# FFN up-projection: inputs normalised once into fresh high/low tiles, in-place Strassen-style input combinations, new set of seven-product chunks

A Trainium2 kernel in Tile, reviewed for correctness before it was run.

## The reference

~~~python
import math
import jax, jax.numpy as jnp
from jax import lax
import numpy as np
D_MODEL = 1024
BATCH = 1
SEQ = 512
DEPTH = 2
N_MIXERS = 2
N_GLA_LAYERS = (DEPTH + 1) // 2
N_ATTN_LAYERS = DEPTH // 2
GRID_W = 64
GLA_HEADS = 4
GLA_KEY_DIM = D_MODEL // 2
GLA_VAL_DIM = D_MODEL
GLA_DK = GLA_KEY_DIM // GLA_HEADS
GLA_DV = GLA_VAL_DIM // GLA_HEADS
GLA_GATE_RANK = 16
GLA_GATE_NORMALIZER = 16.0
GLA_CHUNK = 64
GLA_IN_DIM = 2 * GLA_KEY_DIM + 2 * GLA_VAL_DIM + 2 * GLA_GATE_RANK
ATTN_HEAD_DIM = 128
ATTN_Q_HEADS = D_MODEL // ATTN_HEAD_DIM
ATTN_KV_HEADS = 2
ATTN_GROUP = ATTN_Q_HEADS // ATTN_KV_HEADS
ATTN_QKV_DIM = (ATTN_Q_HEADS + 2 * ATTN_KV_HEADS) * ATTN_HEAD_DIM
QUERY_BLOCK = 128
ROPE_THETA = 10000.0
ROPE_PAIRS_PER_AXIS = ATTN_HEAD_DIM // 4
D_FF = 2816
CONV_WIDTH = 3
NORM_EPS = 1e-6
kernel_name = 'hybrid_gla_gqa2drope_convffn_encoder'
def rmsnorm(x, w):
    xf = x.astype(jnp.float32)
    y = xf * lax.rsqrt(jnp.mean(xf * xf, axis=-1, keepdims=True) + NORM_EPS)
    return (y * w.astype(jnp.float32)).astype(x.dtype)
def gla_chunked(q, k, v, log_a, strict):
    B, H, S, dk = q.shape
    dv = v.shape[-1]
    n = S // GLA_CHUNK
    c = lambda t: t.reshape(B, H, n, GLA_CHUNK, t.shape[-1])
    q, k, v, log_a = c(q), c(k), c(v), c(log_a)
    b = jnp.cumsum(log_a, axis=3)
    b_end = b[:, :, :, -1:, :]
    q_dec = q * jnp.exp(b)
    k_inv = k * jnp.exp(-b)
    mask = jnp.tril(jnp.ones((GLA_CHUNK, GLA_CHUNK), dtype=bool), k=-1 if strict else 0)
    att = jnp.where(mask, jnp.einsum('bhncd,bhnsd->bhncs', q_dec, k_inv), 0.0)
    o_intra = jnp.einsum('bhncs,bhnsv->bhncv', att, v)
    kv_chunk = jnp.einsum('bhncd,bhncv->bhndv', k * jnp.exp(b_end - b), v)
    decay_chunk = jnp.exp(b_end[:, :, :, 0, :])
    def step(state, inp):
        d, kv_c = inp
        return d[..., None] * state + kv_c, state
    _, s_prev = lax.scan(step, jnp.zeros((B, H, dk, dv), jnp.float32),
                         (jnp.moveaxis(decay_chunk, 2, 0), jnp.moveaxis(kv_chunk, 2, 0)))
    s_prev = jnp.moveaxis(s_prev, 0, 2)
    o_inter = jnp.einsum('bhncd,bhndv->bhncv', q_dec, s_prev)
    return (o_intra + o_inter).reshape(B, H, S, dv)
def gla_mixer(h, w_in, w_gate_up_f, b_gate_f, w_gate_up_b, b_gate_b, norm_w, w_out):
    B, S, _ = h.shape
    f32 = jnp.float32
    proj = h @ w_in
    q, k, v, g, r = jnp.split(
        proj, [GLA_KEY_DIM, 2 * GLA_KEY_DIM, 2 * GLA_KEY_DIM + GLA_VAL_DIM,
               2 * GLA_KEY_DIM + 2 * GLA_VAL_DIM], axis=-1)
    r_f, r_b = jnp.split(r, 2, axis=-1)
    def heads(t, d):
        return t.reshape(B, S, GLA_HEADS, d).transpose(0, 2, 1, 3).astype(f32)
    def log_decay(r_dir, w_up, b_up):
        logits = (r_dir @ w_up + b_up).astype(f32)
        return heads(jax.nn.log_sigmoid(logits) / GLA_GATE_NORMALIZER, GLA_DK)
    q = heads(q, GLA_DK) * (GLA_DK ** -0.5)
    k = heads(k, GLA_DK)
    v = heads(v, GLA_DV)
    la_f = log_decay(r_f, w_gate_up_f, b_gate_f)
    la_b = log_decay(r_b, w_gate_up_b, b_gate_b)
    flip = lambda t: jnp.flip(t, axis=2)
    o_f = gla_chunked(q, k, v, la_f, strict=False)
    o_b = flip(gla_chunked(flip(q), flip(k), flip(v), flip(la_b), strict=True))
    o = (o_f + o_b).transpose(0, 2, 1, 3)
    o = rmsnorm(o, norm_w) * jax.nn.silu(g.astype(f32).reshape(B, S, GLA_HEADS, GLA_DV))
    return o.reshape(B, S, GLA_VAL_DIM).astype(h.dtype) @ w_out
def apply_rope(x, cos, sin):
    half = x.shape[-1] // 2
    x1, x2 = x[..., :half], x[..., half:]
    return jnp.concatenate([x1 * cos - x2 * sin, x1 * sin + x2 * cos], axis=-1)
def attn_mixer(h, w_qkv, q_norm, k_norm, w_out, cos, sin):
    B, S, _ = h.shape
    proj = h @ w_qkv
    q, k, v = jnp.split(proj, [ATTN_Q_HEADS * ATTN_HEAD_DIM,
                               (ATTN_Q_HEADS + ATTN_KV_HEADS) * ATTN_HEAD_DIM], axis=-1)
    q = q.reshape(B, S, ATTN_Q_HEADS, ATTN_HEAD_DIM)
    k = k.reshape(B, S, ATTN_KV_HEADS, ATTN_HEAD_DIM)
    v = v.reshape(B, S, ATTN_KV_HEADS, ATTN_HEAD_DIM)
    q = apply_rope(rmsnorm(q, q_norm).astype(jnp.float32), cos, sin).astype(h.dtype)
    k = apply_rope(rmsnorm(k, k_norm).astype(jnp.float32), cos, sin).astype(h.dtype)
    n_blk = S // QUERY_BLOCK
    qb = q.reshape(B, S, ATTN_KV_HEADS, ATTN_GROUP, ATTN_HEAD_DIM).transpose(0, 2, 3, 1, 4)
    qb = qb.reshape(B, ATTN_KV_HEADS, ATTN_GROUP, n_blk, QUERY_BLOCK, ATTN_HEAD_DIM)
    qb = qb.transpose(3, 0, 1, 2, 4, 5)
    k = k.transpose(0, 2, 1, 3)
    v = v.transpose(0, 2, 1, 3)
    scale = ATTN_HEAD_DIM ** -0.5
    def block(q_blk):
        s = jnp.einsum('bkgqd,bksd->bkgqs', q_blk, k).astype(jnp.float32) * scale
        p = jax.nn.softmax(s, axis=-1).astype(v.dtype)
        return jnp.einsum('bkgqs,bksd->bkgqd', p, v)
    o = lax.map(block, qb)
    o = o.transpose(1, 0, 4, 2, 3, 5).reshape(B, S, ATTN_Q_HEADS * ATTN_HEAD_DIM)
    return o @ w_out
def conv_ffn(h, w_up, w_conv, b_conv, w_down):
    u = h @ w_up
    u = lax.conv_general_dilated(
        u, w_conv[:, None, :], window_strides=(1,), padding=[(1, 1)],
        dimension_numbers=('NWC', 'WIO', 'NWC'), feature_group_count=u.shape[-1]) + b_conv
    val, gate = jnp.split(u, 2, axis=-1)
    return (jax.nn.silu(gate) * val) @ w_down
def setup_inputs(seed: int = 0) -> dict:
    key = jax.random.key(seed)
    ks = jax.random.split(key, 20)
    nrm = lambda k, shape, s: jax.random.normal(k, shape, jnp.float32) * s
    NG, NA = N_GLA_LAYERS, N_ATTN_LAYERS
    return {
        'x': nrm(ks[0], (BATCH, SEQ, D_MODEL), 1.0),
        'norm_mix': 1.0 + nrm(ks[1], (DEPTH, D_MODEL), 0.01),
        'norm_ffn': 1.0 + nrm(ks[2], (DEPTH, D_MODEL), 0.01),
        'gla_w_in': nrm(ks[3], (NG, D_MODEL, GLA_IN_DIM), D_MODEL ** -0.5),
        'gla_w_gate_up_f': nrm(ks[4], (NG, GLA_GATE_RANK, GLA_KEY_DIM), GLA_GATE_RANK ** -0.5),
        'gla_b_gate_f': nrm(ks[5], (NG, GLA_KEY_DIM), 0.1),
        'gla_w_gate_up_b': nrm(ks[6], (NG, GLA_GATE_RANK, GLA_KEY_DIM), GLA_GATE_RANK ** -0.5),
        'gla_b_gate_b': nrm(ks[7], (NG, GLA_KEY_DIM), 0.1),
        'gla_norm': 1.0 + nrm(ks[8], (NG, GLA_DV), 0.01),
        'gla_w_out': nrm(ks[9], (NG, GLA_VAL_DIM, D_MODEL), GLA_VAL_DIM ** -0.5),
        'attn_w_qkv': nrm(ks[10], (NA, D_MODEL, ATTN_QKV_DIM), D_MODEL ** -0.5),
        'attn_q_norm': 1.0 + nrm(ks[11], (NA, ATTN_HEAD_DIM), 0.01),
        'attn_k_norm': 1.0 + nrm(ks[12], (NA, ATTN_HEAD_DIM), 0.01),
        'attn_w_out': nrm(ks[13], (NA, ATTN_Q_HEADS * ATTN_HEAD_DIM, D_MODEL),
                          (ATTN_Q_HEADS * ATTN_HEAD_DIM) ** -0.5),
        'ffn_w_up': nrm(ks[14], (DEPTH, D_MODEL, 2 * D_FF), D_MODEL ** -0.5),
        'ffn_w_conv': nrm(ks[15], (DEPTH, CONV_WIDTH, 2 * D_FF), CONV_WIDTH ** -0.5),
        'ffn_b_conv': nrm(ks[16], (DEPTH, 2 * D_FF), 0.01),
        'ffn_w_down': nrm(ks[17], (DEPTH, D_FF, D_MODEL), D_FF ** -0.5),
    }
def reference(x, norm_mix, norm_ffn, gla_w_in, gla_w_gate_up_f, gla_b_gate_f,
              gla_w_gate_up_b, gla_b_gate_b, gla_norm, gla_w_out,
              attn_w_qkv, attn_q_norm, attn_k_norm, attn_w_out,
              ffn_w_up, ffn_w_conv, ffn_b_conv, ffn_w_down):
    S = x.shape[1]
    rows = S // GRID_W
    f32 = jnp.float32
    row_idx = jnp.repeat(jnp.arange(rows, dtype=f32), GRID_W)
    col_idx = jnp.tile(jnp.arange(GRID_W, dtype=f32), rows)
    inv_freq = ROPE_THETA ** (-jnp.arange(ROPE_PAIRS_PER_AXIS, dtype=f32) / ROPE_PAIRS_PER_AXIS)
    ang = jnp.concatenate([row_idx[:, None] * inv_freq, col_idx[:, None] * inv_freq], axis=-1)
    cos = jnp.cos(ang)[None, :, None, :]
    sin = jnp.sin(ang)[None, :, None, :]
    for i in range(DEPTH):
        h = rmsnorm(x, norm_mix[i])
        j = i // N_MIXERS
        if i % N_MIXERS == 0:
            x = x + gla_mixer(h, gla_w_in[j], gla_w_gate_up_f[j], gla_b_gate_f[j],
                              gla_w_gate_up_b[j], gla_b_gate_b[j], gla_norm[j], gla_w_out[j])
        else:
            x = x + attn_mixer(h, attn_w_qkv[j], attn_q_norm[j], attn_k_norm[j],
                               attn_w_out[j], cos, sin)
        x = x + conv_ffn(rmsnorm(x, norm_ffn[i]), ffn_w_up[i], ffn_w_conv[i],
                         ffn_b_conv[i], ffn_w_down[i])
    return x
_drawn_inputs = setup_inputs
def setup_inputs(seed=0):
    import zlib
    import numpy as np
    out = dict(_drawn_inputs(seed))
    spreads = {}
    factors = {'norm_mix': 4.313,
     'norm_ffn': 5.795,
     'gla_b_gate_f': 2.853,
     'gla_b_gate_b': 2.903,
     'gla_norm': 8.0,
     'attn_q_norm': 38.552,
     'attn_k_norm': 45.035,
     'ffn_b_conv': 16.48}
    for name, (base, spread) in spreads.items():
        noise = np.random.default_rng([zlib.crc32(name.encode()), seed]).standard_normal(out[name].shape)
        drawn = base * np.exp(spread * noise) if base else spread * noise
        out[name] = __import__('jax').numpy.asarray(drawn.astype(out[name].dtype))
    for name, factor in factors.items():
        out[name] = (out[name] * factor).astype(out[name].dtype)
    return out
~~~

## The kernel before

This version passed the check below.

Parts that the change does not touch are left out, as marked.

~~~python
import collections
from contextlib import ExitStack
import concourse.bass as bass
from concourse import mybir
from concourse._compat import with_exitstack
from concourse.masks import make_identity, make_lower_triangular
F32 = mybir.dt.float32
F32R = mybir.dt.float32r
U8 = mybir.dt.uint8
AF = mybir.ActivationFunctionType
ALU = mybir.AluOpType
P = 128
S = 512
D = 1024
KC = D // P
NT = S // P
EPS = 1e-6
GH, DK, DV = 4, 128, 256
CHUNK = 64
QH, HD = 8, 128
DFF = 2816
FC = DFF // P
SEG_BANKS = (("acc", "acc", "pt", "pt"), ("s", "s", "acc", "acc"), ("acc", "pt", "pt", "s"), ("s", "acc", "acc", "acc"))
GATE_STEPS, GATE_LAG = (1, 3, 5, 7, 10, 12, 15, 17), 2
LAGS = (5, 6)
Q_STEPS = {1: (0, (4,) * 4), 2: (4, (3, 3, 2, 2, 2, 2, 2)), 3: (11, (2,) * 8)}
Q_READY = {1: (4, (3, 3, 2, 1, 1, 0, 1)), 2: (11, (3, 2, 2, 1, 1, 1, 0, 1)), 3: (19, (3, 2, 2, 1, 1, 1, 0, 1))}
O_STEPS = (20, 22, 24, 27, 30, 33, 34, 34, 35, 35, 36, 37)
NQ, NPART = 4, 2
PLAIN = ([(c, k) for c in range(4) for k in range(16, 20)] + [(c, k) for c in range(4) for k in (20, 21)]
         + [(c, k) for c in range(4, 8) for k in range(16, 22)])
DOWN_AFTER = {9: 0, 17: 1}
SEVEN = (5, 7, 10, 11, 13, 14, 18, 19, 20, 21)
UPA = 3
PA = 4
BYD = 5
LOADS = 3
NR, NH, NL = 4, 4, 4
PC_NORM = 0
PC_BG = PC_NORM + 32
PC_QK = PC_BG + 8
PC_GN = PC_QK + 4
PC_N = PC_GN + 2
@with_exitstack
def hybrid_encoder_kernel(
    ctx: ExitStack,
    tc,
    xT: bass.AP,
    par: bass.AP,
    conv: bass.AP,
    w_gate: bass.AP,
    rope: bass.AP,
    scan_mask: bass.AP,
    w_vg: bass.AP,
    w_r: bass.AP,
    w_kq: bass.AP,
    w_gout: bass.AP,
    w_akq: bass.AP,
    w_av: bass.AP,
    w_aout: bass.AP,
    w_up: bass.AP,
    w_down: bass.AP,
    out: bass.AP,
):
# ... lines 65 to 67 left out
    cp = ctx.enter_context(tc.tile_pool(name="cp", bufs=1))
    sp = ctx.enter_context(tc.tile_pool(name="sp", bufs=1))
    pp = ctx.enter_context(tc.tile_pool(name="pp", bufs=1, space=bass.MemoryType.PSUM))
# ... lines 71 to 74 left out
    PS = {"acc": 3, "s": 2, "pt": 2, "po": 1}
    def bank(tag, n):
        return pp.tile([P, S], F32, tag=tag, bufs=PS[tag], name=nm(n))
    def pair(tag, bufs, dt, n):
        return sp.tile([P, 2 * S], dt, tag=tag, bufs=bufs, name=nm(n))
    def big(dt, n):
        return pair("g", 22, dt, n)
    def tmp(tag, n, w=S):
        return sp.tile([P, w], F32, tag=tag, bufs={"u": 4, "t": 6, "sq": 3}[tag], name=nm(n))
    def tiny(w, n, tag="tiny"):
        return sp.tile([P, 8], F32, tag=tag, bufs={"tiny": 36, "tiny2": 4}[tag], name=nm(n))[:, :w]
    x = [cp.tile([P, S], F32, name=f"x{c}") for c in range(KC)]
    prm = cp.tile([P, PC_N], F32, name="prm")
    class Weights:
        def __init__(self):
            self.todo, self.made, self.by_dma, self.pending = [], {}, [], []
            self.sums, self.last, self.fine = set(), None, []
            self.loaded, self.strip = {}, {}
# ... lines 93 to 98 left out
        def fetch(self, src, i, h):
            key = (id(src), i, h)
            if key in self.loaded:
                return self.loaded.pop(key)
            t = pair("raw", NR, F32, "raw")
            n = 2 if any(src is a and i < m for a, m in self.fine) else 1
            for q in range(n):
# ... lines 106 to 117 left out
        def make(self, key):
# ... lines 119 to 123 left out
            r = self.loaded.pop((id(src), i, h))
            hi, lo = self.two()
            if any(src is a and i < n for a, n in self.by_dma):
                self.low_dma(hi, lo, r)
            else:
                self.split(hi, lo, r, 2 if src is w_vg and i < 2 else 1, src is w_vg and i == 0 and h == 0)
            self.made[id(src), i, h] = (hi, lo)
        def two(self):
            return pair("wh", NH, F32R, "wh"), pair("wl", NL, F32R, "wl")
        def low_dma(self, hi, lo, r):
            act.activation(hi, r, AF.Copy)
            act.activation(lo, r, AF.Copy, scale=-1.0)
            self.pending.append((lo, r))
        def summed(self, src, i, h):
            t1, t3 = self.strip[id(src), i][:2]
            a21, a11, a12, a22 = t1[:, :S], t1[:, S:], t3[:, :S], t3[:, S:]
            if h == 0:
                r = tmp("t", "sum")
                with tc.issue_after(self.last.ins) if self.last else ExitStack():
                    dve.tensor_tensor(r, a21, a11, ALU.add)
                    dve.tensor_tensor(a21, a21, a22, ALU.add)
                hi, lo = self.two()
                for sl, y in ((slice(0, S), r), (slice(S, 2 * S), a11)):
                    act.activation(hi[:, sl], y, AF.Copy)
                    dve.tensor_tensor(lo[:, sl], y, hi[:, sl].bitcast(F32), ALU.subtract)
                return hi, lo
            if h == 1:
                dve.tensor_tensor(a11, a21, a11, ALU.add)
                hi, lo = self.two()
                self.split(hi, lo, t1)
                return hi, lo
            if h == 2:
                hi, lo = self.two()
                self.low_dma(hi, lo, t3)
                return hi, lo
            r = tmp("sq", "sum4")
            dve.tensor_tensor(r, a11, a12, ALU.add)
            hi, lo = (sp.tile([P, S], F32R, tag="sq", bufs=3, name=nm(n)) for n in ("wh4", "wl4"))
            act.activation(hi, r, AF.Copy)
            self.last = dve.tensor_tensor(lo, r, hi.bitcast(F32), ALU.subtract)
            return hi, lo
        def flush(self):
            for lo, r in self.pending:
                pool.dma_start(lo.bitcast(F32), r, accum_op=ALU.add)
            self.pending = []
        def split(self, hi, lo, r, pieces=1, first=False):
            n = 2 * S // pieces
            for q in range(pieces):
                sl = slice(q * n, (q + 1) * n)
                if first and q == 0:
                    dve.tensor_copy(hi[:, sl], r[:, sl])
                else:
                    act.activation(hi[:, sl], r[:, sl], AF.Copy)
                dve.tensor_tensor(lo[:, sl], r[:, sl], hi[:, sl].bitcast(F32), ALU.subtract)
        def half(self, src, n, ahead=1):
            return self.piece(src, n // 2, n % 2, ahead)
        def piece(self, src, i, h, ahead):
            key = (id(src), i, h)
            self.flush()
            while key not in self.made:
                self.make(self.todo.pop(0))
            self.ahead(ahead - len(self.made) + 1)
            return self.made.pop(key)
        def ahead(self, n):
            while self.todo and n > 0:
                self.make(self.todo.pop(0))
# ... lines 190 to 192 left out
    W = Weights()
    up = [w_up[i] for i in range(2)]
    down_w = [w_down[i] for i in range(2)]
    def add_up(layer, chunks):
        for m in chunks:
            W.add(up[layer], (m,), 4 if m in SEVEN else 2)
            if m in SEVEN and m - 1 not in SEVEN and m - 1 not in DOWN_AFTER:
                W.todo[-5:-3] = W.todo[-4], W.todo[-5]
    def add_ffn(layer):
        first = 0
        for m, part in DOWN_AFTER.items():
            add_up(layer, range(first, m + 1))
            W.add(down_w[layer], range(part * NQ, (part + 1) * NQ), 4)
            at = len(W.todo) - 4 * NQ - 1
            W.todo[at : at + 2] = W.todo[at + 1], W.todo[at]
            first = m + 1
        add_up(layer, range(first, FC))
        W.add(down_w[layer], range(NPART * NQ, down_w[layer].shape[0]))
    for a in (w_vg, w_kq, w_gout):
        W.add(a)
    add_ffn(0)
    qk_order = [w_akq[i : i + 1] for i in range(w_akq.shape[0])]
    for a in qk_order[:2] + [w_av] + qk_order[2:] + [w_aout]:
        W.add(a)
    add_ffn(1)
    W.by_dma += [(a, 1) for a in qk_order + [w_av]] + [(w_aout, 2)] + [(up[i], BYD) for i in range(2)]
    W.fine += [(a, 1) for a in qk_order[2:]] + [(w_aout, 4), (up[1], 2)]
    act.dma_start(prm, par)
    raw = [pair("raw", NR, F32, "first") for i in range(4)]
    for c in range(KC):
        r = slice((c % 4) * S, (c % 4 + 1) * S)
        sync.dma_start(x[c], xT[c * P : (c + 1) * P, :])
        sync.dma_start(raw[c // 2][:, (c % 2) * S : (c % 2 + 1) * S], w_vg[c // 4, :, r])
    for n in range(4):
        W.loaded[id(w_vg), n // 2, n % 2] = raw[n]
    eye = tmp("u", "eye")[:, :P]
    make_identity(nc, eye)
    identr = cp.tile([P, P], F32R, name="ident")
    dve.tensor_copy(identr, eye)
    ident = identr.bitcast(F32)
    two = tmp("u", "two")
    dve.memset(two[:, :P], 2.0 ** -5)
    dve.memset(two[:, P : 2 * P], -(2.0 ** -6))
    warm = bank("po", "warm")
    for i in range(8):
        mm(warm[:, :P], two[:, :P], two[:, P : 2 * P], start=i == 0, stop=i == 7)
    halfneg = cp.tile([P, 8], F32, name="halfneg")
    dve.tensor_copy(halfneg, warm[:, :8])
    ones = cp.tile([P, 1], F32, name="ones")
    dve.memset(ones, 1.0 / D)
    bd = cp.tile([P, 2], F32, name="bd")
    dve.memset(bd, 0.0)
    dve.memset(bd[0:64, 0:1], 1.0 / HD)
    dve.memset(bd[64:128, 1:2], 1.0 / HD)
    def rsqrt_eps(src, w, n, scale=None, tag="tiny"):
        t = tiny(w, n, tag)
        if scale is None:
            dve.tensor_scalar(t, src, EPS, None, ALU.add)
        else:
            dve.tensor_scalar(t, src, scale, EPS, ALU.mult, ALU.add)
        r = tiny(w, n, tag)
        pool.tensor_tensor(r, t, halfneg[:, :w], ALU.pow)
# ... lines 255 to 260 left out
    class Norm:
        def __init__(self, idx):
            self.idx = idx
            self.ss = None
            self.hl = [None] * KC
            self.done = 0
        def chunk(self, c, late=False):
            self.high(c)
            self.low(c)
            if not late:
                self.square(c)
        def weight(self, c):
            return prm[:, PC_NORM + self.idx * KC + c : PC_NORM + self.idx * KC + c + 1]
        def high(self, c):
            t = pair("xhl", 8, F32R, "xhl")
            act.activation(t[:, :S], x[c], AF.Copy, scale=self.weight(c))
            self.hl[c] = (t[:, :S], t[:, S:])
        def low(self, c):
            hi, lo = self.hl[c]
            dve.scalar_tensor_tensor(lo, x[c], self.weight(c), hi.bitcast(F32), ALU.mult, ALU.subtract)
        def square(self, c):
            q = tmp("sq", "sq")
            act.activation(q, x[c], AF.Square)
            if self.ss is None:
# ... lines 285 to 288 left out
        def tokens(self):
# ... lines 290 to 295 left out
            self.rtok = cp.tile([P, NT], F32, name=nm("rtok"))
            dve.tensor_copy(self.rtok, r)
        def rows(self):
            b = bcast_rows([self.rtok[:, j : j + 1].to_broadcast([P, P]) for j in range(NT)])
            self.R = sp.tile([P, S], F32, tag="R", bufs=1, name=nm("R"))
            dve.tensor_copy(self.R, b)
    def mm3(ps, wh, wl, mh, ml, start, stop):
        mm(ps, wh, mh, start=start, stop=False)
        mm(ps, wh, ml, start=False, stop=False)
        return mm(ps, wl, mh, start=False, stop=stop)
    def feature_steps(wh, wl, hl, ps):
        for k in range(KC):
            sl = slice(k * P, (k + 1) * P)
            last = mm3(ps, wh[:, sl], wl[:, sl], *hl[k], k == 0, k == KC - 1)
            if k == 2:
                W.flush()
            yield last
    def feature_tile(*a):
        for last in feature_steps(*a):
            pass
        return last
    def token_steps(src, i0, hl, ps, width, per_half):
        for hf in range(KC // per_half):
            wh, wl = W.half(src, i0 + hf)
            late = src is w_vg and i0 > 0 and hf == 0
            for kk in range(per_half):
# ... lines 322 to 324 left out
                if src is w_vg and i0 + hf * per_half + kk < 2:
                    todo.sort(key=lambda a: a[2])
                for a, j, i in todo:
                    k, sl = hf * per_half + a, slice(a * width, (a + 1) * width)
                    mm(ps[j][:, :width], hl[k][i == 2][:, j * P : (j + 1) * P], (wl if i == 1 else wh)[:, sl],
                       start=k == 0 and i == 0, stop=k == KC - 1 and i == 2)
                if kk == 1:
                    W.flush()
                yield
    def token_tiles(*a):
        for _ in token_steps(*a):
            pass
    def out_steps(src, hl, nxt, late):
        pss, ws = {}, {}
        def part(ng, ks):
            if ng not in pss:
                pss[ng] = [bank("s" if ng % 2 else "acc", "op") for _ in range(2)]
            for k in ks:
                hf, kk = divmod(k, 4)
                if (ng, hf) not in ws:
                    ws[ng, hf] = W.half(src, ng * 2 + hf)
                wh, wl = ws[ng, hf]
                for i, (wt, mv) in enumerate(((wh, hl[k][0]), (wh, hl[k][1]), (wl, hl[k][0]))):
# ... lines 348 to 365 left out
    def gla(norm, nxt):
# ... lines 367 to 392 left out
        smask = cp.tile([P, P], U8, name="smask")
# ... lines 394 to 396 left out
        cw = cp.tile([P, 2 * 2 * FC * 4], F32, name="cw")
        rraw = sp.tile([P, KC * 32], F32, tag="sq", bufs=3, name="rraw")
# ... lines 399 to 417 left out
        rst = sp.tile([P, S], F32R, tag="t", bufs=6, name="rst")
        act.activation(rst, rf, AF.Copy)
        dve.tensor_tensor(rst[32:64, :], rf[32:64, :], rst[32:64, :].bitcast(F32), ALU.subtract)
        EK, FK = {}, {}
# ... lines 422 to 465 left out
        def kproj(h):
# ... lines 467 to 470 left out
            dve.tensor_tensor(kqt[:, S:], psk, norm.R, ALU.mult)
        def whole(steps):
            for res in steps:
                pass
# ... lines 475 to 480 left out
        ORDERS = ([0, 1, 2], [3, 2, 1])
        def f32r(tag, n):
            return sp.tile([P, S], F32R, tag=tag, bufs={"u": 4, "t": 6}[tag], name=nm(n))
# ... lines 484 to 531 left out
        def values(h):
            th, tl = pair("wh", NH, F32R, "vrh"), pair("wl", NL, F32R, "vrl")
            for s in range(NT):
                r = v[s][:, h * DV : (h + 1) * DV]
                hi = th[:, s * DV : (s + 1) * DV]
                act.activation(hi, r, AF.Copy)
                dve.tensor_tensor(tl[:, s * DV : (s + 1) * DV], r, hi.bitcast(F32), ALU.subtract)
            return [(th[:, s * DV : (s + 1) * DV], tl[:, s * DV : (s + 1) * DV]) for s in range(NT)]
        def outer(h, kts, at, vs, last):
            st, og = {}, []
            for d, order in enumerate(ORDERS):
                kh, kl = kts[d]
                sa = tmp("t", "sa")
                sb = tmp("t", "sb") if d == 0 else st["b"]
                st["b"] = sb
                step = 1 if d == 0 else -1
# ... lines 548 to 550 left out
                slot = [sa[:, :DV], sa[:, DV:], sb[:, d * DV : (d + 1) * DV]]
                for i, s in enumerate(order):
                    sl = slice(i * P, (i + 1) * P)
                    with tc.issue_after(last.ins):
                        last = mm3(place[i], kh[:, sl], kl[:, sl], *vs[s], True, True)
                act.activation(slot[0], place[0], AF.Copy)
                for i in (1, 2):
                    on_dve = dve.scalar_tensor_tensor(slot[i], slot[i - 1], FK[h, d][:, order[i] : order[i] + 1],
                                                      place[i], ALU.mult, ALU.add)
                for i, s in enumerate(order):
                    st[d, s + step] = slot[i]
            for s in range(NT):
                if s % 2 == 0:
                    bo = bank("pt" if h == GH - 1 else "s", "o")
                og.append(bo[:, (s % 2) * DV : (s % 2 + 1) * DV])
                sl = slice(s * P, (s + 1) * P)
                for i, (l, r) in enumerate(((at[0], vs[s][0]), (at[0], vs[s][1]), (at[1], vs[s][0]))):
                    last = mm(og[s], l[:, sl], r, start=s % 2 == 0 and i == 0, stop=False, skip_group_check=True)
            return st, og, last, on_dve
        gr = {}
        def outputs(h, st, og, last):
            for s in reversed(range(NT)):
                parts = [(EK[h, d][:, s * P : (s + 1) * P], st[d, s]) for d in range(2) if (d, s) in st]
                for i, (l, r) in enumerate(parts):
                    with tc.issue_after(last.ins):
                        last = mm(og[s], l, r, start=False, stop=i == len(parts) - 1, skip_group_check=True)
            return last
        def gated(h, og, after=None):
            oss = tiny(4, "oss")
            for s in range(NT):
                junk = tmp("sq", "junk", DV)
                act.activation(junk, og[s], AF.Square, accum_out=oss[:, s : s + 1])
            ors = rsqrt_eps(oss, NT, "ors", 1.0 / DV)
            gr[h] = big(F32R, "gr")
            for s in range(NT):
                r = g[s][:, h * DV : (h + 1) * DV]
# ... lines 587 to 589 left out
        def tail(h, last=None):
            t3 = gr.pop(h)
            for c in range(2):
                tp = bank("pt", "tp")
                for s in range(NT):
                    with tc.issue_after(last.ins) if last else ExitStack():
                        pe.transpose(tp[:, s * P : (s + 1) * P].bitcast(F32R),
                                     t3[:, s * DV + c * P : s * DV + (c + 1) * P], identr)
                t = big(F32R, "oT") if h < 2 else pair("xhl", 8, F32R, "oT")
                w = prm[:, PC_GN + c : PC_GN + c + 1]
                act.activation(t[:, :S], tp, AF.Copy, scale=w)
                dve.scalar_tensor_tensor(t[:, S:], tp, w, t[:, :S].bitcast(F32), ALU.mult, ALU.subtract)
                oh[2 * h + c] = (t[:, :S], t[:, S:])
        _, kqt = whole(kproj(0))
        ends, on_dve = keys(0, kqt)
        for j in range(NT):
            on_act = act.activation(g[j], g[j], AF.Silu)
        last = qproj(0, kqt)
        for h in range(GH):
            factors(h, kqt)
            if h == 0:
# ... lines 611 to 616 left out
                with tc.issue_after(last.ins):
                    _, kqt = whole(steps)
            elif h < GH - 1:
                last = outputs(h - 1, st, og, last)
# ... lines 621 to 623 left out
                at = masked(banks)
                _, kqt = whole(kproj(h + 1))
            else:
                kts, last = rows(h, ends, last)
# ... lines 628 to 642 left out
        last = outputs(GH - 1, st, og, last)
        gated(GH - 1, og)
        osteps = out_steps(w_gout, oh, nxt, (range(6), (6, 7)))
        for i in range(12):
            if i == 4:
                tail(GH - 2)
            next(osteps)
        sync.dma_start(cw, conv)
        tail(GH - 1)
        for _ in osteps:
            pass
        return cw
    def ffn(layer, norm, cw, nxt):
        w_dn = down_w[layer]
        ahead = {(m + i // 2, i % 2): n for m in DOWN_AFTER for i, n in ((-1, 2), (0, 2), (1, 5))}
        ahead.update({(m - 1 + i // 2, i % 2): n for m in SEVEN for i, n in ((-1, 2), (0, 2), (1, 5))})
        plain = {}
        down = []
        quads = {}
        inputs = []
        begun = []
        def plain_up(m):
            pss = []
            for t in range(2):
                ps = bank("s" if t else "acc", "up")
                feature_tile(*W.half(up[layer], 2 * m + t, max(UPA, ahead.get((m, t), 1))), norm.hl, ps)
                pss.append(ps)
                if t == 0 and m not in DOWN_AFTER:
                    begin_up(m + 1)
                if t == 0 and m in DOWN_AFTER:
                    down.append(down_part(DOWN_AFTER[m], m))
                    next(down[-1])
                if m == 0 and t == 0:
                    norm.tokens()
                elif m == 0:
                    norm.rows()
            for t, ps in enumerate(pss):
                u = tmp("u", "u")
                dve.tensor_tensor(u, ps, norm.R, ALU.mult)
                yield t, u
        def product(pieces, src, strip, pairs, i, dst, start):
            h, o = PLACE[i]
            if h not in pieces:
                pieces[h] = W.piece(src, strip, h, PA)
            wh, wl = pieces[h]
            for j, p in enumerate(pairs):
                sl = slice(o + j * P, o + (j + 1) * P)
                mh, ml = p[i]
                for a, (w, m) in enumerate(((wh, mh), (wh, ml), (wl, mh))):
                    mm(dst, w[:, sl], m, start=start and j == 0 and a == 0, stop=j == len(pairs) - 1 and a == 2,
                       skip_group_check=True)
            W.flush()
        def begin_up(m):
            if m in SEVEN:
                begun.append(seven_up(m))
                next(begun[-1])
        def seven_up(m):
            pieces = {}
            go = lambda *a: product(pieces, up[layer], m, inputs, *a)
            r1 = bank("acc", "r1")[:, :H]
            go(1, r1, True)
            r2 = bank("acc", "r2")[:, :H]
            act.activation(r2, r1, AF.Copy)
            yield
            go(6, r2, False)
            r3 = bank("s", "r3")[:, :H]
            act.activation(r3, r2, AF.Copy)
            r4 = bank("pt", "r4")[:, :H]
            go(7, r4, True)
            go(5, r2, False)
            r5 = bank("pt", "r5")[:, :H]
            go(3, r5, True)
            c, d = tmp("u", "u"), tmp("u", "u")
            act.activation(d[:, :H], r4, AF.Copy)
            act.activation(d[:, H:], r4, AF.Copy)
            dve.tensor_tensor(d[:, H:], d[:, H:], r2, ALU.add)
            act.activation(c[:, H:], r5, AF.Copy)
            dve.tensor_tensor(c[:, H:], c[:, H:], r2, ALU.add)
            dve.tensor_tensor(c[:, H:], c[:, H:], norm.R[:, H:], ALU.mult)
            go(4, r3, False)
            begin_up(m + 1)
            go(2, r1, False)
            dve.tensor_tensor(d[:, :H], d[:, :H], r3, ALU.add)
            dve.scalar_tensor_tensor(d, d, -1.0, norm.R, ALU.mult, ALU.mult)
            yield 1, d
            dve.tensor_tensor(c[:, :H], r1, norm.R[:, :H], ALU.mult)
            yield 0, c
        def act_up(m):
            res = {}
            for t, u in begun.pop(0) if m in SEVEN else plain_up(m):
                cc = ((layer * 2 + t) * FC + m) * 4
                w = lambda i: cw[:, cc + i : cc + i + 1]
                y = tmp("t", "y")
                act.activation(y, u, AF.Identity, scale=w(1), bias=w(3))
                dve.scalar_tensor_tensor(y[:, 1:], u[:, : S - 1], w(0), y[:, 1:], ALU.mult, ALU.add)
                dve.scalar_tensor_tensor(y[:, : S - 1], u[:, 1:], w(2), y[:, : S - 1], ALU.mult, ALU.add)
                res[t] = y
            act.activation(res[1], res[1], AF.Silu)
            dve.tensor_tensor(res[0], res[0], res[1], ALU.mult)
            return res[0]
        H = S // 2
        def split(y, t, o=0, n=S):
            act.activation(t[:, o : o + n], y, AF.Copy)
            dve.tensor_tensor(t[:, S + o : S + o + n], y, t[:, o : o + n].bitcast(F32), ALU.subtract)
        def prepare(p, y1, y2):
            q = tmp("t", "q")
            b11, b12, b21, b22 = y1[:, :H], y1[:, H:], y2[:, :H], y2[:, H:]
            dve.tensor_tensor(q[:, :H], b22, b12, ALU.subtract)
            dve.tensor_tensor(b12, b11, b12, ALU.subtract)
            t = [big(F32R, "gu") for _ in range(3)]
            if p % 2 == 0:
                quads["half"] = big(F32R, "gu")
            t4 = quads["half"]
            split(y2, t[1])
            split(y1, t[0])
            dve.scalar_tensor_tensor(q[:, H:], b12, -1.0, b22, ALU.mult, ALU.subtract)
            split(q, t[2])
            dve.scalar_tensor_tensor(b21, q[:, H:], -1.0, b21, ALU.mult, ALU.subtract)
            o = (p % 2) * H
            split(b21, t4, o, H)
            half = lambda a, i: (a[:, i : i + H], a[:, S + i : S + i + H])
            quads[p] = {1: half(t[0], 0), 5: half(t[0], H), 2: half(t[1], 0), 3: half(t[1], H),
                        7: half(t[2], 0), 6: half(t[2], H), 4: half(t4, o)}
        def prepare_input(p):
            y1, y2, q = (tmp("t", n) for n in ("x1", "x2", "q"))
            for i, y in enumerate((y1, y2)):
                act.activation(y, x[2 * p + i], AF.Copy, scale=norm.weight(2 * p + i))
            b11, b12, b21, b22 = y1[:, :H], y1[:, H:], y2[:, :H], y2[:, H:]
            dve.tensor_tensor(q[:, :H], b22, b12, ALU.subtract)
            dve.tensor_tensor(b12, b11, b12, ALU.subtract)
            t = [big(F32R, "xt") for _ in range(2)]
            split(b12, t[0], 0, H)
            dve.scalar_tensor_tensor(q[:, H:], b12, -1.0, b22, ALU.mult, ALU.subtract)
            split(q, t[1])
            dve.scalar_tensor_tensor(b21, q[:, H:], -1.0, b21, ALU.mult, ALU.subtract)
            split(b21, t[0], H, H)
            half = lambda a, i: (a[:, i : i + H], a[:, S + i : S + i + H])
            whole = lambda k, i: tuple(a[:, i : i + H] for a in norm.hl[k])
            inputs.append({1: whole(2 * p, 0), 5: half(t[0], 0), 2: whole(2 * p + 1, 0), 3: whole(2 * p + 1, H),
                           7: half(t[1], 0), 6: half(t[1], H), 4: half(t[0], H)})
        PLACE = {1: (0, S), 7: (0, 0), 6: (1, S), 5: (1, 0), 2: (2, 0), 4: (2, S), 3: (3, 0)}
        def down_part(part, m):
            pairs = [quads.pop(part * NQ + i) for i in range(NQ)]
            st = [{} for _ in range(NQ)]
            pieces = [{} for _ in range(NQ)]
            go = lambda n, *a: product(pieces[n], w_dn, part * NQ + n, pairs, *a)
            def begin(n):
                r = st[n]
                r[1] = bank("acc", "r1")
                go(n, 1, r[1][:, :H], True)
                r[2] = bank("acc", "r2")
                act.activation(r[2][:, :H], r[1][:, :H], AF.Copy)
            begin(0)
            yield
            for n in range(NQ):
                r, c, d = st[n], x[2 * n], x[2 * n + 1]
                r1, r2 = r[1][:, :H], r[2][:, :H]
                go(n, 6, r2, False)
                r3 = bank("s", "r3")[:, :H]
                act.activation(r3, r2, AF.Copy)
                r4 = bank("pt", "r4")[:, :H]
                go(n, 7, r4, True)
                go(n, 5, r2, False)
                r5 = tmp("u", "r5", H)
                act.activation(r5, r2, AF.Copy)
                go(n, 4, r3, False)
                two = lambda a: a.rearrange("p (o t) -> p o t", t=H)
                dve.tensor_tensor(two(d), two(d), two(r4).to_broadcast([P, 2, H]), ALU.subtract)
                dve.tensor_tensor(d[:, H:], d[:, H:], r5, ALU.subtract)
                dve.tensor_tensor(d[:, :H], d[:, :H], r3, ALU.subtract)
                go(n, 3, r2, False)
                dve.tensor_tensor(c[:, H:], c[:, H:], r2, ALU.add)
                if n + 1 < NQ:
                    begin(n + 1)
                else:
                    begin_up(m + 1)
                go(n, 2, r1, False)
                dve.tensor_tensor(c[:, :H], c[:, :H], r1, ALU.add)
        def end(c, ps):
            if nxt is not None or c < KC - 1:
                dve.tensor_tensor(x[c], x[c], ps, ALU.add)
                if nxt is not None:
                    nxt.chunk(c)
                else:
                    sync.dma_start(out[c * P : (c + 1) * P, :], x[c])
            else:
                for sl, queue in ((slice(0, S // 2), sync), (slice(S // 2, S), act)):
                    dve.tensor_tensor(x[c][:, sl], x[c][:, sl], ps[:, sl], ALU.add)
                    queue.dma_start(out[c * P : (c + 1) * P, sl], x[c][:, sl])
        held = []
        for m in range(FC):
            held.append(act_up(m))
            if m < KC // 2:
                prepare_input(m)
            if m in DOWN_AFTER:
                for _ in down[-1]:
                    pass
            if m % 2 == 0:
                continue
            if m < 2 * NQ * NPART:
                prepare(m // 2, *held)
            else:
                for i, y in enumerate(held):
                    t = big(F32R, "gu")
                    split(y, t)
                    plain[m - 1 + i] = (t[:, :S], t[:, S:])
            held = []
        cur, open_ = None, {}
        for u, (c, k) in enumerate(PLAIN):
            if u % 8 == 0:
                cur = W.half(w_dn, NPART * NQ * 2 + u // 8)
            sl = slice((u % 8) * P, (u % 8 + 1) * P)
            if c not in open_:
                open_[c] = bank("s" if c == 3 else "acc", "dn")
            mm3(open_[c], cur[0][:, sl], cur[1][:, sl], *plain[k], k == 2 * NQ * NPART, k == FC - 1)
            if k == FC - 1:
                end(c, open_[c])
    def attention(norm, nxt):
        act.preload_act_table_set("natural_log_exp_and_others")
        cs = big(F32, "rope")
        sync.dma_start(cs, rope)
        cos, sin = cs[:, :S], cs[:, S:]
        eps = cp.tile([P, 2 * NT], F32, name="eps")
        eps = {1.0: eps[:, :NT], float(HD): eps[:, NT:]}
        by_block = lambda a: a.rearrange("p (j o) -> p j o", o=1).to_broadcast([P, NT, 2])
        by_two = lambda a: a.rearrange("p (j e) -> p j e", e=2)
        def scale_tok(sq, by, keep):
            ps = bank("acc", "hs")
# ... lines 871 to 874 left out
            o = cp.tile([P, 8], F32, name=nm(keep))
            pool.tensor_tensor(o, t, halfneg, ALU.pow)
            return o
        def roped(i, wcol, by, keep, tag="acc"):
            pa, pb = bank(tag, "A"), bank(tag, "B")
            yield from feature_steps(*W.half(qk_order[i], 0), norm.hl, pa)
            yield from feature_steps(*W.half(qk_order[i], 1), norm.hl, pb)
            qa, qb = tmp("sq", "qa"), tmp("sq", "qb")
            act.activation(qa, pa, AF.Square)
            act.activation(qb, pb, AF.Square)
            dve.tensor_tensor(qa, qa, qb, ALU.add)
            yield
            wa, wb = prm[:, wcol : wcol + 1], prm[:, wcol + 1 : wcol + 2]
            t = [tmp("u", "rt") for _ in range(4)]
            rt = ((t[0], pa, wa, cos), (t[2], pa, wa, sin), (t[1], pb, wb, sin), (t[3], pb, wb, cos))
            def turned(n):
# ... lines 891 to 902 left out
            yield
            res = big(F32, "ry")
            res = [res[:, :S], res[:, S:]]
            sub = dve if tag == "s" or keep == "ksc" else pool
            def head(e):
                r = slice(64 * e, 64 * e + 64)
                sub.tensor_tensor(res[e][0:64, :], t[0][r, :], t[1][r, :], ALU.subtract)
                pool.tensor_tensor(res[e][64:128, :], t[2][r, :], t[3][r, :], ALU.add)
                return res[e]
            return head, sc
        def split(y, tile_):
            act.activation(tile_[:, :S], y, AF.Copy)
            dve.tensor_tensor(tile_[:, S:], y, tile_[:, :S].bitcast(F32), ALU.subtract)
        def whole(gen):
            while True:
                try:
# ... lines 919 to 921 left out
        def kpair():
            head, ksc = yield from roped(0, PC_QK + 2, 1.0, "ksc")
            ky, kk = [head(0)], []
            yield
            ky.append(head(1))
            for e in range(2):
                yield
                ps = bcast_rows([ksc[:, 2 * j + e : 2 * j + e + 1].to_broadcast([P, P]) for j in range(NT)])
                dve.tensor_tensor(ky[e], ky[e], ps, ALU.mult)
                t = big(F32R, "k")
                split(ky[e], t)
                kk.append(t)
            return kk
        heads = {}
        def qpair(i, tag="acc"):
            head, sc = yield from roped(1 + i, PC_QK, float(HD), "qsc", tag)
            for e in range(2):
                y = head(e)
                yield
                t = big(F32R, "q")
                split(y, t)
                heads[2 * i + e] = (t, sc, e)
                yield
# ... lines 945 to 956 left out
        run(qg, 8)
        kk = whole(kg)
        run(qg, 2)
        ps = [bank("acc" if j < 2 else "pt", "av") for j in range(NT)]
        vg2 = token_steps(w_av, 0, norm.hl, ps, 2 * HD, 4)
        run(qg, 2)
        run(vg2, 1)
# ... lines 964 to 996 left out
        def copy(h, j):
# ... lines 998 to 1000 left out
            else:
                t = sp.tile([P, S], F32R, tag="tR"[n - 4], bufs=(6, 1)[n - 4], name=nm("pr"))
# ... lines 1003 to 1062 left out
def _layout(inputs):
# ... lines 1064 to 1083 left out
    col = np.tile(np.arange(64, dtype=np.float32), 8)
# ... lines 1085 to 1124 left out
def kernel(**inputs):
# ... lines 1126 to 1132 left out
    for name, a in _layout(inputs).items():
        arrays[f"in_{name}_dram"] = a
        args[name] = nc.dram_tensor(f"in_{name}_dram", a.shape, _mybir.dt.from_np(a.dtype), kind="ExternalInput").ap()
    args["out"] = nc.dram_tensor("out_0_dram", (D, S), _mybir.dt.from_np(_np.dtype("float32")), kind="ExternalOutput").ap()
# ... lines 1137 to 1141 left out
~~~

## The change

The change moves the token normalisation of the FFN from the results of the up-projection to its inputs. Once `norm.R` is known, `rescale` writes x times weight times R into four tiles and splits them into high and low parts, with the low part finished by an accumulating DMA. Later chunks then use PSUM results without a multiply by R. The input combinations for the seven-product chunks are built in place in the scaled tiles and stored in the slots that `norm.hl` frees. The DMA-made low parts of the up weights go back to the Vector engine, and the seven-product set and the preparation points shift to match.

~~~diff
--- before.py
+++ after.py
@@ -29,13 +29,14 @@
 NQ, NPART = 4, 2
 PLAIN = ([(c, k) for c in range(4) for k in range(16, 20)] + [(c, k) for c in range(4) for k in (20, 21)]
          + [(c, k) for c in range(4, 8) for k in range(16, 22)])
 DOWN_AFTER = {9: 0, 17: 1}
-SEVEN = (5, 7, 10, 11, 13, 14, 18, 19, 20, 21)
+SEVEN = (7, 10, 11, 13, 14, 16, 18, 19, 20, 21)
 UPA = 3
 PA = 4
-BYD = 5
 LOADS = 3
+SWITCH = 4
+INPUT_AT = {3: (0,), 4: (1,), 5: (2,), 6: (3,)}
 NR, NH, NL = 4, 4, 4
 PC_NORM = 0
 PC_BG = PC_NORM + 32
 PC_QK = PC_BG + 8
@@ -153,9 +154,9 @@
                 self.split(hi, lo, t1)
                 return hi, lo
             if h == 2:
                 hi, lo = self.two()
-                self.low_dma(hi, lo, t3)
+                self.split(hi, lo, t3)
                 return hi, lo
             r = tmp("sq", "sum4")
             dve.tensor_tensor(r, a11, a12, ALU.add)
             hi, lo = (sp.tile([P, S], F32R, tag="sq", bufs=3, name=nm(n)) for n in ("wh4", "wl4"))
@@ -214,9 +215,9 @@
     qk_order = [w_akq[i : i + 1] for i in range(w_akq.shape[0])]
     for a in qk_order[:2] + [w_av] + qk_order[2:] + [w_aout]:
         W.add(a)
     add_ffn(1)
-    W.by_dma += [(a, 1) for a in qk_order + [w_av]] + [(w_aout, 2)] + [(up[i], BYD) for i in range(2)]
+    W.by_dma += [(a, 1) for a in qk_order + [w_av]] + [(w_aout, 2)]
     W.fine += [(a, 1) for a in qk_order[2:]] + [(w_aout, 4), (up[1], 2)]
     act.dma_start(prm, par)
     raw = [pair("raw", NR, F32, "first") for i in range(4)]
     for c in range(KC):
@@ -660,13 +661,24 @@
         down = []
         quads = {}
         inputs = []
         begun = []
+        scaled, fresh = [], []
+        def rescale():
+            for p in range(KC // 2):
+                xr = big(F32, "xr")
+                for i in range(2):
+                    c = 2 * p + i
+                    dve.scalar_tensor_tensor(xr[:, i * S : (i + 1) * S], x[c], norm.weight(c), norm.R, ALU.mult, ALU.mult)
+                hi, lo = big(F32R, "nh"), big(F32R, "nl")
+                W.low_dma(hi, lo, xr)
+                scaled.append(xr)
+                fresh.extend((hi[:, i * S : (i + 1) * S], lo[:, i * S : (i + 1) * S]) for i in range(2))
         def plain_up(m):
             pss = []
             for t in range(2):
                 ps = bank("s" if t else "acc", "up")
-                feature_tile(*W.half(up[layer], 2 * m + t, max(UPA, ahead.get((m, t), 1))), norm.hl, ps)
+                feature_tile(*W.half(up[layer], 2 * m + t, max(UPA, ahead.get((m, t), 1))), norm.hl if m < SWITCH else fresh, ps)
                 pss.append(ps)
                 if t == 0 and m not in DOWN_AFTER:
                     begin_up(m + 1)
                 if t == 0 and m in DOWN_AFTER:
@@ -675,11 +687,14 @@
                 if m == 0 and t == 0:
                     norm.tokens()
                 elif m == 0:
                     norm.rows()
+                    rescale()
             for t, ps in enumerate(pss):
-                u = tmp("u", "u")
-                dve.tensor_tensor(u, ps, norm.R, ALU.mult)
+                u = ps
+                if m < SWITCH:
+                    u = tmp("u", "u")
+                    dve.tensor_tensor(u, ps, norm.R, ALU.mult)
                 yield t, u
         def product(pieces, src, strip, pairs, i, dst, start):
             h, o = PLACE[i]
             if h not in pieces:
@@ -712,21 +727,19 @@
             go(5, r2, False)
             r5 = bank("pt", "r5")[:, :H]
             go(3, r5, True)
             c, d = tmp("u", "u"), tmp("u", "u")
-            act.activation(d[:, :H], r4, AF.Copy)
-            act.activation(d[:, H:], r4, AF.Copy)
-            dve.tensor_tensor(d[:, H:], d[:, H:], r2, ALU.add)
+            two = lambda a: a.rearrange("p (o t) -> p o t", t=H)
+            act.activation(two(d), two(r4).to_broadcast([P, 2, H]), AF.Copy, scale=-1.0)
+            dve.tensor_tensor(d[:, H:], d[:, H:], r2, ALU.subtract)
             act.activation(c[:, H:], r5, AF.Copy)
             dve.tensor_tensor(c[:, H:], c[:, H:], r2, ALU.add)
-            dve.tensor_tensor(c[:, H:], c[:, H:], norm.R[:, H:], ALU.mult)
             go(4, r3, False)
             begin_up(m + 1)
             go(2, r1, False)
-            dve.tensor_tensor(d[:, :H], d[:, :H], r3, ALU.add)
-            dve.scalar_tensor_tensor(d, d, -1.0, norm.R, ALU.mult, ALU.mult)
+            dve.tensor_tensor(d[:, :H], d[:, :H], r3, ALU.subtract)
             yield 1, d
-            dve.tensor_tensor(c[:, :H], r1, norm.R[:, :H], ALU.mult)
+            act.activation(c[:, :H], r1, AF.Copy)
             yield 0, c
         def act_up(m):
             res = {}
             for t, u in begun.pop(0) if m in SEVEN else plain_up(m):
@@ -763,24 +776,20 @@
             half = lambda a, i: (a[:, i : i + H], a[:, S + i : S + i + H])
             quads[p] = {1: half(t[0], 0), 5: half(t[0], H), 2: half(t[1], 0), 3: half(t[1], H),
                         7: half(t[2], 0), 6: half(t[2], H), 4: half(t4, o)}
         def prepare_input(p):
-            y1, y2, q = (tmp("t", n) for n in ("x1", "x2", "q"))
-            for i, y in enumerate((y1, y2)):
-                act.activation(y, x[2 * p + i], AF.Copy, scale=norm.weight(2 * p + i))
-            b11, b12, b21, b22 = y1[:, :H], y1[:, H:], y2[:, :H], y2[:, H:]
-            dve.tensor_tensor(q[:, :H], b22, b12, ALU.subtract)
-            dve.tensor_tensor(b12, b11, b12, ALU.subtract)
-            t = [big(F32R, "xt") for _ in range(2)]
-            split(b12, t[0], 0, H)
-            dve.scalar_tensor_tensor(q[:, H:], b12, -1.0, b22, ALU.mult, ALU.subtract)
-            split(q, t[1])
-            dve.scalar_tensor_tensor(b21, q[:, H:], -1.0, b21, ALU.mult, ALU.subtract)
-            split(b21, t[0], H, H)
-            half = lambda a, i: (a[:, i : i + H], a[:, S + i : S + i + H])
-            whole = lambda k, i: tuple(a[:, i : i + H] for a in norm.hl[k])
-            inputs.append({1: whole(2 * p, 0), 5: half(t[0], 0), 2: whole(2 * p + 1, 0), 3: whole(2 * p + 1, H),
-                           7: half(t[1], 0), 6: half(t[1], H), 4: half(t[0], H)})
+            y = scaled[p]
+            b11, b12, b21, b22 = (y[:, n * H : (n + 1) * H] for n in range(4))
+            dve.tensor_tensor(b11, b11, b12, ALU.subtract)
+            dve.tensor_tensor(b12, b22, b12, ALU.subtract)
+            dve.scalar_tensor_tensor(b22, b11, -1.0, b22, ALU.mult, ALU.subtract)
+            dve.scalar_tensor_tensor(b21, b22, -1.0, b21, ALU.mult, ALU.subtract)
+            hi, lo = pair("xhl", 8, F32R, "xt"), pair("xhl", 8, F32R, "xt")
+            W.low_dma(hi, lo, y)
+            part = lambda n: (hi[:, n * H : (n + 1) * H], lo[:, n * H : (n + 1) * H])
+            whole = lambda k, i: tuple(a[:, i : i + H] for a in fresh[k])
+            inputs.append({1: whole(2 * p, 0), 5: part(0), 2: whole(2 * p + 1, 0), 3: whole(2 * p + 1, H),
+                           7: part(1), 6: part(3), 4: part(2)})
         PLACE = {1: (0, S), 7: (0, 0), 6: (1, S), 5: (1, 0), 2: (2, 0), 4: (2, S), 3: (3, 0)}
         def down_part(part, m):
             pairs = [quads.pop(part * NQ + i) for i in range(NQ)]
             st = [{} for _ in range(NQ)]
@@ -831,10 +840,10 @@
                     queue.dma_start(out[c * P : (c + 1) * P, sl], x[c][:, sl])
         held = []
         for m in range(FC):
             held.append(act_up(m))
-            if m < KC // 2:
-                prepare_input(m)
+            for p in INPUT_AT.get(m, ()):
+                prepare_input(p)
             if m in DOWN_AFTER:
                 for _ in down[-1]:
                     pass
             if m % 2 == 0:
~~~

## The check

The check is the build for the chip, then a run in the instruction-level simulator with its race detector on. The run must end, and the outputs must be finite and agree with the reference within bounds. The ways it can end:

A. it passes
B. a data race: two accesses to the same memory (SBUF, PSUM or DRAM) that nothing orders, a PSUM bank conflict among them
C. a semaphore race: a wait that different increments can meet, or an increment or clear that is not ordered with a wait and can change what the wait sees
D. deadlock or hang: instructions wait on each other for ever, whether the build finds the cycle, the simulator stops, or the run times out
E. NaN or inf turns up in an output or on the way
F. wrong values: finite, but they differ from the reference by more than the check allows
G. a read of memory that was never written or still holds another tile's data, or an access out of bounds
H. the build refuses the kernel: no space, an operand or instruction that the hardware rules do not allow, or a check of the builder such as low-precision accumulation
I. the chip stops the program with an error

## The review, before the run

**Order of `inputs` against its first reader.** This is the place that deserves the least trust. `product` walks the list as it stands at trace time: `for j, p in enumerate(pairs)`, with `stop=j == len(pairs) - 1`. For the up-projection `pairs` is `inputs`, which must hold four entries.

- The new schedule is `INPUT_AT = {3: (0,), 4: (1,), 5: (2,), 6: (3,)}`, and it runs after `held.append(act_up(m))`. Pair 3 is therefore appended only once `act_up(6)` has returned.
- The first seven-product chunk is now 7. It is not begun at trip 7. `plain_up(6)` does `if t == 0 and m not in DOWN_AFTER: begin_up(m + 1)`, and `begin_up(7)` calls `next` on `seven_up(7)`. That traces `go(1, r1, True)` at once.
- At that point `inputs` holds pairs 0, 1 and 2. Product 1 of chunk 7 is accumulated over three pairs, closes its group with `stop` at j == 2, and is copied to `r2`. Nothing adds pair 3 later.
- Products 6, 7, 5, 3, 4 and 2 run at trip 7 with all four pairs.
- The old code prepared all four pairs at m = 0..3 and first began chunk 5 in trip 4, so its list was complete.

**Size of the error.** `r1` lacks A11·B11 for x chunk 6. `r1` feeds all four quadrants through the `r2` and `r3` copies, so val and gate for both token halves are wrong in chunk 7. The missing term is one of eight K chunks, about sqrt(1/8) = 0.35 of the spread of u. After the gating product that is roughly half of one hidden chunk in 22, or about 10% of the FFN output. It happens in both layers. All values stay finite, and a kernel built on three-pass products is unlikely to face bounds that allow this.

**Checked and found safe.**
- Algebra of `prepare_input`: b11−b12, b22−b12, −b11'−b22 and −b22'−b21 match the old products 5, 7, 6 and 4, and `part(0)`, `part(1)`, `part(3)`, `part(2)` select them.
- `seven_up` signs: d is −r4−r3 and −r4−r2, and c is r1 and r5+r2, as before without R. The broadcast view of `r4` has the form already used in `down_part`.
- Accumulating DMAs: `rescale` leaves its DMAs pending at m = 0, and the next `W.piece` flushes them. Pair 3's flush comes in `W.piece` for product 6, before its matmuls. The in-place writes to `xr` are traced after the flushed read, so Tile orders them.
- Tag "g", 22 slots: 8 for `nh`/`nl` and up to 14 for four `gu` pairs make exactly 22 at m = 7, with every `xr` released. At m = 5 the peak is 8+7+2+4 = 21.
- Tag "xhl", 8 slots: `norm.hl` is last read in trip 3, and the eight `xt` tiles come after that. The next norm writes its tiles after chunk 21.
- PSUM "acc", 3 banks: the plain result plus `r1` and `r2` fit. Reading `u = ps` directly holds the plain bank until the convolution, which is traced before the next claim.
- PSUM operands: each convolution instruction on the Vector engine has one PSUM input, within the limit in the Trainium skill's "PSUM — Partial Sum Buffer".
- Written bits: columns :H of the acc and s banks were set by earlier matmuls, so `start=False` onto the copied seed adds as it did before.
- Weight order: the swaps in `add_up` and `add_ffn` still fit with 16 in `SEVEN` and 17 in `DOWN_AFTER`.
- Low parts by DMA as a moving operand: `w_av` already does this.

**Remaining doubts.** The exact 22-slot fit leaves a little room for a slot deadlock, and the left-out lines could hide a builder rule. Neither has a concrete path in the code shown.

Chances: A 3%, B 1%, C 0.5%, D 3%, E 0.5%, F 89%, G 1%, H 2%, I 0%.

Forecast: F

## The result

The version gave wrong values.

~~~text
output 0 (1, 512, 1024): relative error 1.443e-01 (under 2e-2 is asked for); farthest at (0, 287, 330): 122.15611267089844 for 78.32473754882812
~~~

## Why

**The fault.** Product 1 of the first seven-product chunk is traced while the list it walks holds three of its four entries.

`product` loops over the list in Python, at build time: `for j, p in enumerate(pairs):`, with `stop=j == len(pairs) - 1 and a == 2`. For the up-projection, `go` passes `inputs`. Whatever is missing from that list at the call never becomes an instruction of that product.

**Order of events in each call of `ffn`.**
- `INPUT_AT = {3: (0,), 4: (1,), 5: (2,), 6: (3,)}` is consulted after `held.append(act_up(m))`. Pairs 0, 1 and 2 are appended at the ends of trips 3, 4 and 5.
- Trip 6 starts with `act_up(6)`. Chunk 6 is not in `SEVEN`, so `plain_up(6)` runs. Its `t == 0` step calls `begin_up(m + 1)`, and 7 is in `SEVEN`.
- `begin_up(7)` calls `next(begun[-1])`, so `seven_up(7)` traces `go(1, r1, True)` and the copy of `r1` into `r2`. The list has length 3, so the group closes at j == 2.
- Only then does `act_up(6)` return and `prepare_input(3)` append pair 3.
- Products 6, 7, 5, 3, 4 and 2 of chunk 7 are traced in trip 7 with four pairs.

Three matmuls are thus absent: those of product 1 for `whole(2 * p, 0)` with p = 3, which is x chunk 6, first half of the tokens.

**How it reaches the output.** `r1` seeds `r2`, `r2` seeds `r3`, and `r1` also becomes `c[:, :H]`. Both halves of `c` and both halves of `d` therefore lack the term. In the second token half the error comes from a token 256 places earlier. The farthest element printed, token 287, lies in that half, which is consistent with this but does not prove it.

As a rough estimate, one of eight K chunks is missing, about 0.35 of the spread of u. After the gate that is about half of one hidden chunk in 22, or about 0.1 of an FFN output, in each of two layers. The printed 1.443e-01 has that size. How the check defines its relative error is not shown.

**Why no other check spoke.** Every tile read was written, and every group was closed. The build has nothing to object to in a shorter sum.

**What the change did.** Before, `prepare_input` ran in trips 0 to 3 and the first seven-product chunk was 5, begun within trip 4. The list was complete by then. `INPUT_AT` moves the last append from trip 3 to the part of trip 6 after `act_up(6)`; `SEVEN` starting at 7 moves the first begin from trip 4 to trip 6, inside `act_up(6)`, which is not late enough to make up for it. The scaling by R, the sign changes in `seven_up`, the in-place combinations and the removal of `BYD` are not needed to explain the result.

**Smallest repair (not run).** `INPUT_AT = {3: (0,), 4: (1,), 5: (2, 3)}`. Pair 3 is then appended at the end of trip 5, before `plain_up(6)` begins chunk 7. The eight `xhl` slots should be free, because `norm.hl` is last read in trip 3, and `xr` of pair 3 can be released a trip sooner. The pending DMAs are issued by the flush in the next `W.piece`. This restores the missing matmuls, so it should cure this fault; whether that version builds and passes is not shown.

**Not settled.** No repaired version was run, so a second, smaller error under this one is not excluded.

## On a chip

The fault would do the same harm on a chip: the three matmuls are emitted in neither layer, so any machine that runs this program sums three pairs instead of four in that product, and a shorter sum raises no error by itself. This rests on the code alone, since the list is walked while the kernel is built.

## The review in hindsight

The review was right about both the cause and the letter. The step that decided it was placing the append and the read in trace order within one trip: "Pair 3 is therefore appended only once `act_up(6)` has returned", set against the `begin_up(m + 1)` inside `plain_up(6)`. It did not stop at "chunk 7 needs its inputs by trip 7" but followed `next(begun[-1])` to the first `go`.

It also compared the old schedule, where the first begin fell in trip 4 after the last append in trip 3.

Its size estimate of about 10% of an FFN output was enough to tell a failure from rounding under the 2e-2 limit. It describes the error as a missing K chunk for all four quadrants without saying that the second token half receives another token's term; the size is the same and the forecast does not depend on it.

## What to carry to other kernels

When a kernel is built by Python generators, a list that one part of the builder fills and another walks must be complete at the moment of the walk, not at the trip the consumer is named after. When work is begun a trip ahead, list the appends and the first read in trace order, including calls nested inside the trip. A loop bound such as `len(pairs)` that also sets `stop` will close a short sum silently, so a length check before the walk is worth its line. Whenever a preparation schedule and a consumer schedule are moved in one change, count both again.
